# A change to a kernel

A Trainium2 kernel in raw Bass. Each change is traced through the code before it is run; then its result is given, and at the end why.

## The inputs

From the reference program:

~~~python
D_MODEL = 1024
BATCH = 1
SEQ = 256
DEPTH = 2
N_CONV_LAYERS = DEPTH // 2
N_ATTN_LAYERS = DEPTH - N_CONV_LAYERS
CONV_WIDTH = 3
HEAD_DIM = 64
N_HEADS = D_MODEL // HEAD_DIM
BRANCHES = ((128, 1), (512, 4), (2048, 16))
N_BRANCHES = len(BRANCHES)
Q_WIDTH = N_BRANCHES * N_HEADS * HEAD_DIM
D_FF = -(-8 * D_MODEL // (3 * 256)) * 256
ROPE_THETA = 10000.0
RMS_EPS = 1e-6
NEG_INF = -1e30
DEPTH_2 = 1
ATTN_HEADS = 8
HEAD_DIM_2 = D_MODEL // 16
ATTN_WIDTH = ATTN_HEADS * HEAD_DIM_2
ROPE_DIM = HEAD_DIM_2 // 4
ROPE_THETA_2 = 500000.0
MOBA_BLOCK = 256
MOBA_TOP_K = 3
QUERY_CHUNK = 64
POOL_WINDOWS = (2, 4, 8, 16)
POOL_GROUPS = len(POOL_WINDOWS)
POOL_WIDTH = D_MODEL // 2
POOL_GROUP_DIM = POOL_WIDTH // POOL_GROUPS
N_BRANCHES_2 = 2
IN_WIDTH = 3 * ATTN_WIDTH + POOL_WIDTH + N_BRANCHES_2 * D_MODEL
D_FF_2 = 2816
EPS = 1e-6
NEG_INF_2 = -1e30
_drawn_inputs = setup_inputs
def setup_inputs(seed=0):
    out = dict(first_inputs(seed))
    for name, value in second_inputs(seed + 1).items():
        if name != "x":
            out[name + "_2"] = value
    return out
def setup_inputs(seed=0):
    import zlib
    import numpy as np
    out = dict(_drawn_inputs(seed))
    spreads = {}
    factors = {'norm_mix_g_2': 8.0,
     'b_gate_2': 6.418,
     'q_norm_g_2': 8.0,
     'k_norm_g_2': 8.0,
     'pool_scale_2': 2.897,
     'norm_ffn_g_2': 7.173,
     'conv_b_2': 7.83}
    for name, (base, spread) in spreads.items():
        noise = np.random.default_rng([zlib.crc32(name.encode()), seed]).standard_normal(out[name].shape)
        drawn = base * np.exp(spread * noise) if base else spread * noise
        out[name] = __import__('jax').numpy.asarray(drawn.astype(out[name].dtype))
    for name, factor in factors.items():
        out[name] = (out[name] * factor).astype(out[name].dtype)
    return out
~~~

## The kernel

This version passes the check below. Parts that the changes do not touch are left out, as marked.

~~~python
from contextlib import ExitStack
import numpy as np
import concourse.bass as bass
from concourse import mybir
F32 = mybir.dt.float32
F32R = mybir.dt.float32r
BF16 = mybir.dt.bfloat16
I32 = mybir.dt.int32
ALU = mybir.AluOpType
ACT = mybir.ActivationFunctionType
AX = mybir.AxisListType
ds = bass.ds
P = 128
D = 1024
T = 256
# ... lines 16 to 22 left out
NEG = -1e30
# ... lines 24 to 36 left out
class Phase:
    def __init__(self, name, count, kt, cols, pieces, loops=0, empty_last=False, banked=True):
        self.name, self.count, self.cols, self.pieces = name, count, cols, pieces
        self.kts = kt if isinstance(kt, tuple) else (kt,) * 4
# ... lines 41 to 55 left out
def build(nc, a, out):
# ... lines 57 to 59 left out
    with ctx:
# ... lines 61 to 73 left out
        SLOT = 3072
# ... lines 75 to 95 left out
        cos = at("cos", [P, T], F32)
        sin = at("sin", [P, T], F32)
# ... lines 98 to 121 left out
        qkT = at("qkT", [P, 6, T], F32, e + 8192)
# ... lines 123 to 125 left out
        rot_s = at("rot_s", [P, 3, 2, T], F32, names["w_lo"][0] + SLOT * 4)
        rot_x = at("rot_x", [P, 2, T], F32, names["w_lo"][0] + SLOT * 4 + 6144)
        rot_t = at("rot_t", [P, 2, T], F32, names["w_lo"][0] + SLOT * 4 + 8192)
# ... lines 129 to 151 left out
        ps = ctx.enter_context(nc.psum_tensor("ps", [P, 8, 512], F32))
# ... lines 153 to 203 left out
        for ph in phases:
# ... lines 205 to 248 left out
        qk_summed_up = sem("qk_summed_up")
        qk_swapped = sem("qk_swapped")
        low_copied = sem("low_copied")
        parity_turned = sem("parity_turned")
        roped = sem("roped")
        qk_turned = sem("qk_turned")
# ... lines 255 to 271 left out
        def slot(t, s, ph, j=0):
# ... lines 273 to 308 left out
        after = {"conv_out": 1, "down0": 2, "w_o": 3, "down1": 4, "w_out2": 5, "down2": 6}
# ... lines 310 to 339 left out
        rparity = small[:, 42:44]
        def by_parity(t):
            return t.rearrange("p (b c) -> p c b", c=2)
        def by_token(t):
            return t[:].unsqueeze(1).to_broadcast([P, 2, T])
# ... lines 345 to 348 left out
        def run(eng, ph, body, chain=None, per=0, peel=0):
# ... lines 350 to 364 left out
        def wait_emptied(eng, ph, j, i, back=0):
            n = ph.n0 + j - back
            if isinstance(i, int):
# ... lines 368 to 375 left out
        def raw_level(ph, j, i, h_):
            n = ph.n0 + j
            if isinstance(i, int):
# ... lines 379 to 389 left out
        def ahead(ph, j, i, split, by):
            if isinstance(i, int):
# ... lines 392 to 418 left out
        def _(sp):
            def load(ph, j, i):
                n = ph.n(j, i)
                late = (ph.empty_last and (not isinstance(i, int) or i > 0)) or (ph.name == "w_o" and j < 2)
                for part in range(2):
# ... lines 424 to 427 left out
                    elif not isinstance(i, int) or n >= 2:
# ... lines 429 to 444 left out
            def load_post(bi):
                if bi == 1:
                    sp.wait_ge(up_set, 4)
                elif bi == 3:
                    sp.wait_ge(roped, ROPES)
# ... lines 450 to 483 left out
        def _(pe):
            def ready(ph, j, i, bank=True):
                pe.wait_ge(lo_ready, ph.n2(j, i) + 2)
                n = ph.n0 + j + (4 * i if isinstance(i, int) else 0)
                if bank and (used[n] > 0 or not isinstance(i, int)):
                    pe.wait_ge(emptied[n % 4], used[n] if isinstance(i, int) else i + used[n])
            def feature_major(ph, j, hi, lo, bank=None, kt=None, k0=0, signal=True, tile=None, middle=None):
# ... lines 491 to 494 left out
                for m in range(ph.cols // P):
# ... lines 496 to 498 left out
                    for k in range(kt):
                        if tile and m == 0:
                            tile(k)
                        low = lo[k // 4][:, k % 4, :] if isinstance(lo, list) else lo[:, k, :]
# ... lines 503 to 541 left out
            def tokens(ph, j, t, ks, bank, hi, lo, k0=0, first=False, last=False, tile=None):
# ... lines 543 to 545 left out
                for k in ks:
                    if tile:
                        tile(k0 + k)
                    low = lo[(k0 + k) // 4][:, (k0 + k) % 4, tok(t)] if isinstance(lo, list) else lo[:, k0 + k, tok(t)]
# ... lines 550 to 666 left out
            def turn_parity():
# ... lines 668 to 672 left out
                ins.then_inc(parity_turned, 1)
# ... lines 674 to 683 left out
            def attn_step(i, project, attend):
                ph, q = by_name["qkv"], i - 1
                first = isinstance(i, int) and i == 0
                tail = isinstance(i, int) and i == 8
                second = isinstance(i, int) and i == 1
                banks = TILE_BANK_0
                def score():
                    if isinstance(i, int) and i == 1:
                        pe.wait_ge(v_stored, 1)
                    pe.wait_ge(roped, q * 3 + 3)
                    for qt in range(2):
                        for g in range(3):
                            k = slice(0, T) if g == 0 else tok(qt)
                            for hh in range(2):
                                f = slice(hh * HD, (hh + 1) * HD)
                                o0 = S_AT + hh * 1024 + qt * 512 + (0, 256, 384)[g]
                                ins = nc.tensor.matmul(flat[:, o0:o0 + k.stop - k.start], qkT[f, g, tok(qt)], qkT[f, 3 + g, k],
                                                       start=True, stop=True, skip_group_check=True)
                                if (qt, g) == (1, 2):
                                    ins.then_inc(scored, 1)
                def turn_p():
                    pe.wait_ge(max_set, q * 2 + 2)
                    if not (isinstance(i, int) and i == 1):
                        pe.wait_ge(o_stored, q)
                    for hh in range(2):
                        pe.wait_ge(prob_set, q * 2 + (hh + 1))
                        for qt in range(2):
                            for block in range(4):
                                s0, d0 = hh * 1024 + qt * 512 + block * P, S_AT + hh * 1024 + block * T + qt * P
                                ins = nc.tensor.transpose(flat[:, d0:d0 + P], prob[:, s0:s0 + P], ident[:])
                    ins.then_inc(prob_turned, 1)
                def value(q):
                    pe.wait_ge(prob_stored, q + 1)
                    pe.wait_ge(v_stored, q + 1)
                    for g in range(3):
                        for kt in range(2):
                            for hh in range(2):
                                f = slice(hh * HD, (hh + 1) * HD)
                                p0 = hh * 1024 + ((kt * T) if g == 0 else (g + 1) * T + kt * P)
                                o0 = O_AT if g == 0 else O_AT + kt * P
                                w = T if g == 0 else P
                                ins = nc.tensor.matmul(flat[f, o0:o0 + w], v_tok[:, kt, g * P + hh * HD:g * P + (hh + 1) * HD],
                                                       prob[:, p0:p0 + w], start=(g == 0 and kt == 0), stop=(g == 2),
                                                       skip_group_check=True)
                    ins.then_inc(head_done, 1)
                def turn_raw(w):
                    pe.wait_ge(raw_copied, 3 + w)
                    for t in range(2):
                        for g in range(3):
                            c = (w * 3 + g) * T + t * P
                            ins = nc.tensor.transpose(flat[:, c:c + P], qk_raw[:, 2 * w + t, g * P:(g + 1) * P], ident[:])
                    ins.then_inc(qk_turned, 1)
                def project_tile(m):
                    j, g, bank = m // 3, m % 3, m % 3
# ... lines 738 to 748 stand in the diff
                    ins.then_inc(product_done if g == 2 else tile_done, 1)
# ... lines 750 to 756 stand in the diff
                        token_major(ph, 2, 1, V_BANK[1], x_hi, x_lo, signal=2, parity=True)
                def out_tiles(j, t, ks, first=False, last=False):
                    return tokens(by_name["w_o"], j, t, ks, Y_BANK[3][t][j % 2], m_hi, m_lo, k0=j // 2 * 4, first=first,
                                  last=last)
                if first:
                    ready(ph, 0, i, bank=False)
                    tokens_high(ph, 0, 0, range(KD), banks[0], m_hi, 2)
                    turn_x(2, 1, 0)
                    tokens_low(ph, 0, 0, range(4), banks[0], m_lo, 2)
                    turn_x(2, 1, 1)
                    tokens_low(ph, 0, 0, range(4, KD), banks[0], m_lo, 2).then_inc(tile_done, 1)
                    tokens_hi_weights(ph, 1, 0, range(KD), banks[2], x_hi, x_lo, 2, 1)
                    tokens_lo_weights(ph, 1, 0, range(KD), banks[2], x_hi).then_inc(tile_done, 1)
                    tokens_high(ph, 0, 1, range(KD), banks[1], m_hi, 2)
                    tokens_low(ph, 0, 1, range(KD), banks[1], m_lo, 2).then_inc(product_done, 1)
                    token_major(ph, 1, 1, banks[3], x_hi, x_lo, signal=1, tile=tile_in(2, 1, 1))
                    ready(ph, 2, i, bank=False)
# ... lines 774 to 781 stand in the diff
                    score()
# ... lines 783 to 789 stand in the diff
                    pe.wait_ge(lo_ready, w.n2(2, 0) + 1)
                    out_tiles(2, 0, range(2))
                    turn_p()
                    out_tiles(1, 0, range(4), first=True)
                    value(q)
# ... lines 795 to 802 stand in the diff
                        project_tile(0)
                        project_tile(1)
                    project_tile(2)
                    project_tile(3)
                    turn_p()
                    project_tile(4)
                    project_tile(5)
                    value_tile(0)
                    value_tile(1)
            def hybrid_turn(r):
                bk = qk_chunk(r) % 4
                pe.wait_ge(roped, ROPES + r + 1)
                for t in range(2):
                    for w in range(2):
                        ins = nc.tensor.transpose(ps[:, bk + 4 * t, w * P:(w + 1) * P], qk[:, t, w * P:(w + 1) * P],
                                                  ident[:])
                ins.then_inc(qk_turned, 1)
            def pair_scores(r):
                if r > 0:
                    pe.wait_ge(prob_stored, PAIRS + 2 * r)
                for qt in range(2):
                    c, w = tok(qt), P * (qt + 1)
                    for hh in range(2):
                        f = slice(hh * HD, (hh + 1) * HD)
                        ins = nc.tensor.matmul(ps[:, PAIR_S[hh], qt * P:qt * P + w], qk2[f, 0, r, c], qk2[f, 1, r, 0:w],
                                               start=True, stop=True, skip_group_check=True)
                        if qt == 1:
                            ins.then_inc(scored, 1)
            def pair_turn(r):
                for hh in range(2):
                    pe.wait_ge(prob_set, HEADS + 2 * r + hh + 1)
                    turn_probs(prob2[:, hh], PAIR_S[hh] * 512, 1)
# ... lines 835 to 857 left out
            def emit(ph):
# ... lines 859 to 867 left out
                elif name in ("up0", "up1"):
# ... lines 869 to 881 left out
                    def body(j, i):
                        first = isinstance(i, int) and i == 0 and j < 2
# ... lines 884 to 889 left out
                        for t in range(2):
                            ins = tokens(ph, j, t, range(4), 2 * p + t, x_hi, x_lo, k0=k0, first=(k0 == 0), last=(k0 > 0))
                            if k0 and t == 0:
                                ins.then_inc(pair_a_done, 1)
                                turn_pair(ph, i * 2 + (p - 1), 1 - p, guard=not (isinstance(i, int) and i * 2 + p < 3))
                        ins.then_inc(product_done, 1)
                    run(pe, ph, body, peel=1)
                elif name == "up2":
                    def body(j, i):
                        if isinstance(i, int) and i == 0 and j < 2:
# ... lines 900 to 1074 left out
        def _(act):
            def split(ph, j, i, parts=(0, 1)):
                n, s = ph.n(j, i), (ph.n0 + j) % 4
                for part in parts:
                    r, src = raw_slot(ph, j, part)
                    act.wait_ge(raw_in[r], raw_level(ph, j, i, part))
                    if part == 0 and (not isinstance(i, int) or n >= 4):
                        act.wait_ge(product_done, n - 3)
                    a, b = ph.part(j, part)
                    nc.scalar.activation(w_hi[:, s, a * ph.cols:b * ph.cols], src, ACT.Copy)\
                        .then_inc(hi_ready, 3 if part and ph.empty_last and j == 2 else 1)
# ... lines 1086 to 1158 left out
            for half in range(2):
# ... lines 1160 to 1163 left out
                split(phases[0], 0, 0, parts=(half,))
# ... lines 1165 to 1180 left out
            def hidden_high(ph, u, p, i):
                act.wait_ge(act_turned, u + (pair0[ph.name] + 1))
                nc.scalar.activation(a_hi[:, ds(i * 4 + 2 * p, 2), :], ps[:, 4 + p, :].rearrange("p (m t) -> p m t", m=2),
                                     ACT.Copy).then_inc(mid_hi, 1)
            def up_body(ph):
                bi = {"up0": 1, "up1": 3}[ph.name]
                def body(j, i):
                    p = j // 2
                    u = i * 2 + p
                    first = isinstance(i, int) and u == 0
                    early = isinstance(i, int) and u < 3
# ... lines 1192 to 1196 left out
                    else:
# ... lines 1198 to 1200 left out
                        silu(ph, u, p, 0, i, guard=not (isinstance(i, int) and u < 2))
# ... lines 1202 to 1204 left out
            def last_high(ph, u):
                act.wait_ge(mid_ready, 4 + u + 1)
                nc.scalar.activation(a_hi[:, ds(u * 2, 2), :], mid[:, 0], ACT.Copy).then_inc(mid_hi, 1)
            def up_conv_body(ph):
                def body(j, i):
                    first = isinstance(i, int) and i + j == 0
# ... lines 1211 to 1214 left out
                    for m in range(2):
                        f = i * 4 + (j // 2 * 2 + j % 2 * KF + m)
                        ins = nc.scalar.activation(gate[:, j % 2, m, :], scaled[:, j % 2, m, :], ACT.Identity,
                                                   bias=vec[:, ds(f + col["conv_b_2"], 1)],
                                                   scale=vec[:, ds(f + col["conv_w_2_2"], 1)])
                    ins.then_inc(conv_base, 1)
                    if j % 2 == 0 and not first:
                        last_high(ph, u - 1)
                    if j % 2 == 1:
                        act.wait_ge(taps_done, i * 4 + j)
                        nc.scalar.activation(flat2(gate[:, 0]), flat2(gate[:, 0]), ACT.Silu).then_inc(silu_done, 1)
                    ahead(ph, j, i, split, 3)
                return body
            def softmax_exp(src, spans, c, at_):
                act.wait_ge(max_set, c + 1)
                for t, cols in enumerate(spans):
                    nc.scalar.activation(src[:, cols], src[:, cols], ACT.Exp, bias=small[:, at_[1] + t:at_[1] + t + 1],
                                         scale=QSCALE, accum_out=small[:, at_[2] + t:at_[2] + t + 1]).then_inc(exped, 1)
            def attn_step(i, project, attend, last=False):
                ph, q = by_name["qkv"], i - 1
                tail, w_o_ = not project, by_name["w_o"]
                def exps():
                    for hh in range(2):
                        c = hh * 1024
                        softmax_exp(prob[:, c:c + 1024], (slice(0, 512), slice(512, 1024)), q * 2 + hh, SOFT2[hh])
                def turned():
                    act.wait_ge(prob_turned, q + 1)
                    nc.scalar.activation(prob[:], flat[:, S_AT:S_AT + 2048], ACT.Copy).then_inc(prob_stored, 1)
                def copy_low(m):
                    if m % 3 == 2:
                        act.wait_ge(product_done, ph.n(m // 3, i) + 1)
                    else:
                        act.wait_ge(tile_done, i * 5 + (m // 3 * 2 + m % 3 - 1))
# ... lines 1248 to 1259 stand in the diff
                        split(*next_chunk(ph, ph.count + j))
                    else:
                        split(ph, j, i + 1)
                def store_y():
                    act.wait_ge(head_done, q)
                    nc.scalar.activation(by_parity(y[:, ds(q - 1, 1), :].rearrange("p o t -> p (o t)")),
                                         flat[:, O_AT:O_AT + T].rearrange("p (c b) -> p c b", c=2), ACT.Copy)\
                        .then_inc(o_stored, 1)
                if tail:
                    split(w_o_, 2, 0)
                    store_y()
                    exps()
                    act.wait_ge(o_stored, 7)
                    nc.scalar.activation(m_hi[:, 6, :], y[:, 6, :], ACT.Copy).then_inc(o_hi, 1)
                    act.wait_ge(lo_ready, 2 * w_o_.n0)
                    split(w_o_, 3, 0)
                    warm(3)
                    turned()
                    act.wait_ge(head_done, PAIRS)
                    nc.scalar.activation(by_parity(m_hi[:, 7, :]), flat[:, O_AT:O_AT + T].rearrange("p (c b) -> p c b", c=2),
# ... lines 1280 to 1289 stand in the diff
                    if not second:
                        store_y()
# ... lines 1292 to 1302 stand in the diff
                    copy_low(3)
                    if last:
                        act.wait_ge(product_done, ph.n(0, i) + 1)
                        act.wait_ge(o_stored, 6)
                        nc.scalar.activation(flat2(m_hi[:, 0:6, :]), flat2(y[:, 0:6, :]), ACT.Copy).then_inc(o_hi, 6)
                    swap(1)
                    turned()
                    copy_low(4)
                    copy_low(5)
                    swap(2)
                    split_next(1)
            def hybrid_part(what, k):
                if what == "square":
                    bk = qk_chunk(k) % 4
                    act.wait_ge(product_done, qk_chunk(k) + 1)
                    if k > 0:
                        act.wait_ge(qk_summed, k)
                    if k == 0:
                        act.wait_ge(col_set, 2 * 4 + 2)
                    for t in range(2):
                        ins = nc.scalar.activation(acc[:, t, :], ps[:, bk + 4 * t, 0:256], ACT.Square,
                                                   scale=rcol[:, t:t + 1])
                    ins.then_inc(qk_squared, 1)
                elif what == "root":
                    act.wait_ge(qk_summed, k + 1)
                    nc.scalar.activation(small[:, 16:24], small[:, 8:16], ACT.Sqrt, bias=small[:, 0:1],
                                         scale=1.0 / HD).then_inc(qk_rooted, 1)
                elif what == "store":
                    bk = qk_chunk(k) % 4
                    act.wait_ge(qk_turned, TURNS + k + 1)
                    act.wait_ge(v_stored, 8 + k + 1)
                    for t in range(2):
                        ins = nc.scalar.activation(qk2[:, :, k, tok(t)],
                                                   ps[:, bk + 4 * t, 0:256].rearrange("p (w c) -> p w c", w=2), ACT.Copy)
# ... lines 1337 to 1340 left out
                elif what == "turned":
                    for hh in range(2):
                        act.wait_ge(prob_turned, PAIRS + 2 * k + hh + 1)
                        nc.scalar.activation(probT2[:, hh], ps[:, PAIR_S[hh], 0:384], ACT.Copy).then_inc(prob_stored, 1)
                else:
                    act.wait_ge(head_done, PAIRS + 2 * k + 2)
                    nc.scalar.activation(t_hi[:, k, :], ps[:, PAIR_O, 0:T], ACT.Copy).then_inc(o_hi, 1)
# ... lines 1348 to 1351 left out
            def emit(ph):
                name = ph.name
                if name == "conv_in":
                    for l in range(ph.count):
                        i, r, s = l // 3, l % 3, (ph.n0 + l) % 4
                        ahead(ph, l % 4, l // 4, split, 3)
                        if r == 0:
# ... lines 1359 to 1361 left out
                            nc.scalar.activation(flat2(gate[:, i % 2]), ps[:, s, :], ACT.Copy)\
                                .then_inc(emptied[s], 1)
                        if l == 5:
                            act.wait_ge(angle_set, 1)
                            nc.scalar.activation(sin[:], turns[:], ACT.Sin).then_inc(table_set, 1)
                            nc.scalar.activation(cos[:], ang[:], ACT.Sin).then_inc(table_set, 1)
                        if r == 2:
                            wait_emptied(act, ph, l % 4, l // 4)
                            nc.scalar.activation(a_hi[:, 2 * i:2 * i + 2, :], mid[:, i % 2], ACT.Copy)\
# ... lines 1371 to 1415 left out
                elif name == "qkv2b":
                    for r in (2, 3):
# ... lines 1418 to 1421 left out
                        if r == 3:
                            act.wait_ge(pooled, 1)
                            nc.scalar.activation(t_hi[:], u_pad[:, :, 16:], ACT.Copy).then_inc(pool_hi, 1)
# ... lines 1425 to 1453 left out
                elif name == "branches":
# ... lines 1455 to 1457 left out
                    for j in range(4):
# ... lines 1459 to 1462 left out
                        nc.scalar.activation(mix_hi[:, 2 * j:2 * j + 2, :], mid[:, j % 2], ACT.Copy).then_inc(mid_hi, 1)
# ... lines 1464 to 1486 left out
        def _(dve):
            link = Chain(dve, v_seq)
            def split(ph, j, i, parts=(0, 1)):
                s = (ph.n0 + j) % 4
                two = ph.empty_last and j == 2
                for part in parts:
                    r, src = raw_slot(ph, j, part)
                    dve.wait_ge(hi_ready, ph.n2(j, i) + (part + 1))
                    a, b = ph.part(j, part)
                    c = slice(a * ph.cols, b * ph.cols)
                    nc.vector.tensor_tensor(w_lo[:, s, c], src, w_hi[:, s, c], ALU.subtract)\
                        .then_inc(lo_ready, 3 if part and two else 1)
# ... lines 1499 to 1510 left out
            def gain_y(bi, t, half):
# ... lines 1512 to 1516 left out
                if half == 0:
                    nc.vector.tensor_scalar(small[:, 68 + t:69 + t], small[:, 64 + t:65 + t], 1.0 / D, EPS, ALU.mult,
                                            ALU.add).then_inc(bias_set, 1)
            def residual(bi, t):
                dve.wait_ge(y_rooted, 2 * (bi - 1) + t + 1)
                link(nc.vector.reciprocal(small[:, 72 + t:73 + t], small[:, 70 + t:71 + t]))
                for half in range(2):
                    c = half_cols(half)
                    nc.vector.scalar_tensor_tensor(out=h[:, t, c], in0=yg[:, t, c], scalar=small[:, 72 + t:73 + t],
                                                   in1=h[:, t, c], op0=ALU.mult, op1=ALU.add).then_inc(h_set, 1)
# ... lines 1527 to 1535 left out
            def scale_tables():
                dve.wait_ge(table_set, 2)
                nc.vector.tensor_tensor(cos[:], cos[:], rstd[:], ALU.mult)
                link(nc.vector.tensor_tensor(sin[:], sin[:], rstd[:], ALU.mult))
            def set_diag(bi):
                dve.wait_ge(col_set, 2 * bi + 2)
                for t in range(2):
                    ins = nc.vector.tensor_scalar(diag[bi][:, t, :], ident[:], rcol[:, t:t + 1], None, ALU.mult)
                ins.then_inc(diag_set, 1)
            def set_row(bi):
                dve.wait_ge(row_done, ROW_INDEX[bi] + 1)
                link(nc.vector.tensor_copy(rstd[:], ps[:, ROW_BANK[bi], 0:T]))
            def boundary(bi, prev):
# ... lines 1549 to 1564 left out
                if bi == 4:
                    set_diag(bi)
# ... lines 1567 to 1571 left out
            for half in range(2):
                for k in range(4 * half, 4 * half + 4):
                    low_pair(0, k, 4 + k // 2)
                split(phases[0], 0, 0, parts=(half,))
# ... lines 1576 to 1578 left out
            set_diag(0)
            def angles():
                dve.wait_ge(const_in, N_CONST)
                link(nc.vector.tensor_copy(pos_f[:], pos_i[:]))
                link(nc.vector.tensor_scalar(ang[:], pos_f[:], invf[:, 0:1], None, ALU.mult))
                link(nc.vector.tensor_scalar(turns[:], ang[:], 1.0 / (2 * np.pi), ROUND, ALU.mult, ALU.add))
                link(nc.vector.tensor_scalar(turns[:], turns[:], ROUND, None, ALU.subtract))
                for part in TWO_PI_PARTS:
                    link(nc.vector.scalar_tensor_tensor(out=ang[:], in0=turns[:], scalar=-part, in1=ang[:],
                                                        op0=ALU.mult, op1=ALU.add))
                link(nc.vector.tensor_scalar(turns[:], ang[:], PI_SAFE, -PI_SAFE, ALU.min, ALU.max))
                link(nc.vector.tensor_scalar(ang[:], ang[:], float(np.pi / 2), None, ALU.add))
                link(nc.vector.tensor_scalar(wrap[:], ang[:], float(np.pi), -2 * float(np.pi), ALU.is_gt, ALU.mult))
                link(nc.vector.tensor_tensor(ang[:], ang[:], wrap[:], ALU.add))
# ... lines 1593 to 1604 left out
            def up_body(ph):
                bi = {"up0": 1, "up1": 3}[ph.name]
                def body(j, i):
                    p = j // 2
                    u = i * 2 + p
                    first = isinstance(i, int) and u == 0
# ... lines 1611 to 1623 left out
            def up_conv_body(ph):
                def body(j, i):
                    first = isinstance(i, int) and i == 0 and j < 2
# ... lines 1627 to 1630 left out
                    nc.vector.tensor_tensor(scaled[:, j % 2], ps[:, s, :].rearrange("p (m t) -> p m t", m=2),
                                            by_token(rstd), ALU.mult).then_inc(emptied[s], 1)
# ... lines 1633 to 1636 left out
                    for back in (1, 2):
                        for m in range(2):
                            f = i * 4 + (j // 2 * 2 + j % 2 * KF + m + (2 - back) * 2 * KF)
                            o = gate[:, j % 2, m, back:T]
                            ins = nc.vector.scalar_tensor_tensor(
                                out=o, in0=scaled[:, j % 2, m, 0:T - back],
                                scalar=vec[:, ds(f + col["conv_w_2_01"], 1)], in1=o, op0=ALU.mult, op1=ALU.add)
                        if back == 1:
                            link(ins)
                    ins.then_inc(taps_done, 1)
                return body
            def masked_max(src, mask, parts, c, at_):
                dve.wait_ge(scored, c + 1)
                if not isinstance(c, int):
                    nc.vector.memset(small[:, 40:41], 0.0)
                for t, (cols, ps0) in enumerate(parts):
                    w = cols.stop - cols.start
                    ins = nc.vector.tensor_tensor_reduce(src[:, cols], flat[:, ps0:ps0 + w], mask[:, cols], 1.0,
                                                         -3.0e38, ALU.add, ALU.max, small[:, at_[0] + t:at_[0] + t + 1])
                link(ins)
                nc.vector.tensor_scalar(small[:, at_[1]:at_[1] + 2], small[:, at_[0]:at_[0] + 2], -QSCALE, None, ALU.mult)\
                    .then_inc(max_set, 1)
            def normalise(src, spans, c, at_):
                dve.wait_ge(exped, c * 2 + 2)
                link(nc.vector.reciprocal(small[:, at_[3]:at_[3] + 2], small[:, at_[2]:at_[2] + 2]))
                for t, cols in enumerate(spans):
                    ins = nc.vector.tensor_scalar(src[:, cols], src[:, cols], small[:, at_[3] + t:at_[3] + t + 1], None,
                                                  ALU.mult)
                ins.then_inc(prob_set, 1)
            def copy_raw(n, bank):
                w, t = n // 2, n % 2
                if t == 0:
                    dve.wait_ge(tile_done, w + 1)
# ... lines 1670 to 1686 stand in the diff
                nc.vector.tensor_tensor(qkT[:, 2 * n:2 * n + 2, :].rearrange("p j (c b) -> p j c b", c=2),
                                        rot_t[:].rearrange("p j (b c) -> p j c b", c=2),
                                        rot_x[:].rearrange("p j (b c) -> p j c b", c=2), ALU.add).then_inc(roped, 1)
            def attn_step(i, project, attend, last=False):
                ph, q, w_o_ = by_name["qkv"], i - 1, by_name["w_o"]
                banks = TILE_BANK_0
                def max_of(hh):
                    c = hh * 1024
                    masked_max(prob[:, c:c + 1024], mask3, ((slice(0, 512), S_AT + c), (slice(512, 1024), S_AT + c + 512)),
                               q * 2 + hh, SOFT2[hh])
                def scale(hh):
                    c = hh * 1024
                    normalise(prob[:, c:c + 1024], (slice(0, 512), slice(512, 1024)), q * 2 + hh, SOFT2[hh])
                def split_next(j):
                    if last:
                        split(*next_chunk(ph, ph.count + j))
                    else:
                        split(ph, j, i + 1)
                def store_v(t):
                    if t == 0:
                        dve.wait_ge(tile_done, q * 5 + 3)
                        if not (isinstance(i, int) and i == 1):
                            dve.wait_ge(head_done, q)
                    else:
                        dve.wait_ge(product_done, ph.n(3, q) + 1)
                    v_bank = TILE_BANK_0[4 + t] if isinstance(i, int) and i == 1 else V_BANK[t]
                    nc.vector.tensor_scalar(v_tok[:, t, :], ps[:, v_bank, 0:384], rparity[:, t:t + 1], None, ALU.mult)\
                        .then_inc(v_stored if t else va_stored, 1)
                if not project:
                    split(w_o_, 2, 0, parts=(0,))
                    store_v(0)
                    store_v(1)
                    max_of(0)
                    max_of(1)
                    scale(0)
                    scale(1)
                    output_low(6, 7)
                    split(w_o_, 2, 0, parts=(1,))
                    split(w_o_, 3, 0)
                    dve.wait_ge(o_hi, KD)
                    nc.vector.tensor_tensor(by_parity(m_lo[:, 7, :]), flat[:, O_AT:O_AT + T].rearrange("p (c b) -> p c b", c=2),
# ... lines 1728 to 1765 stand in the diff
                    sum_tile(i, 3)
                    split_next(0)
                    rope(i, 1)
                    sum_tile(i, 4)
                    if last:
                        output_low(0, 6)
                    sum_tile(i, 5)
                    rope(i, 2)
                    split_next(1)
            def output_low(k0, k1):
                dve.wait_ge(o_hi, k1)
                nc.vector.tensor_tensor(flat2(m_lo[:, k0:k1, :]), flat2(y[:, k0:k1, :]), flat2(m_hi[:, k0:k1, :]),
                                        ALU.subtract).then_inc(o_split, k1 - k0)
            def hybrid_qkv(r):
                bk = qk_chunk(r) % 4
                dve.wait_ge(qk_squared, r + 1)
                nc.vector.tensor_reduce(small[:, 8:16], acc[:].rearrange("p t (g c) -> p (t g) c", c=HD), AX.X, ALU.add)\
                    .then_inc(qk_summed, 1)
                dve.wait_ge(qk_rooted, r + 1)
                link(nc.vector.reciprocal(small[:, 24:32], small[:, 16:24]))
                if r > 0:
                    dve.wait_ge(qk_turned, TURNS + r)
                q4 = qk[:].rearrange("p t (g c) -> p t g c", c=HD)
                inv = small[:, 24:32].rearrange("p (t g) -> p t g", t=2)
                link(nc.vector.tensor_tensor(inv, inv, rcol.unsqueeze(2).to_broadcast([P, 2, 4]), ALU.mult))
                inv = inv.unsqueeze(3).to_broadcast([P, 2, 4, HD])
                for t in range(2):
                    ins = nc.vector.tensor_scalar(v2[:, t, r, :], ps[:, bk + 4 * t, 256:384], rcol[:, t:t + 1], None,
                                                  ALU.mult)
                ins.then_inc(v_stored, 1)
                for t in range(2):
                    ins = nc.vector.tensor_tensor(q4[:, t], ps[:, bk + 4 * t, 0:256].rearrange("p (g c) -> p g c", c=HD),
                                                  inv[:, t], ALU.mult)
                link(ins)
# ... lines 1800 to 1802 left out
                link(ins)
# ... lines 1804 to 1807 left out
                link(nc.vector.tensor_tensor(turn_b[:, :, :, 8:16], q4[:, :, :, 0:8], table(24, 8), ALU.mult))
                nc.vector.tensor_tensor(q4[:, :, :, 0:16], turn_a[:], turn_b[:], ALU.add).then_inc(roped, 1)
            def gate_logits(ph, l, k0):
                s = (ph.n0 + l) % 4
                dve.wait_ge(product_done, ph.n0 + l + 1)
                nc.vector.tensor_tensor(gates[:, k0:k0 + 2, :], ps[:, s, :].rearrange("p (m t) -> p m t", m=2),
                                        by_token(rstd), ALU.mult).then_inc(emptied[s], 1)
# ... lines 1815 to 1830 left out
            def add_y(bi, t, half):
                wait_y(dve, bi, t, half)
                c = half_cols(half)
                nc.vector.tensor_tensor(h[:, t, c], h[:, t, c], ps[:, Y_BANK[bi][t][half], :], ALU.add)\
# ... lines 1835 to 1838 left out
            def emit(ph):
                name = ph.name
                if name == "conv_in":
                    for l in range(ph.count):
                        i, r, s = l // 3, l % 3, (ph.n0 + l) % 4
                        ahead(ph, l % 4, l // 4, split, 2)
                        if l == 1:
                            set_row(0)
                            link(nc.vector.tensor_tensor(r_sq[:], rstd[:], rstd[:], ALU.mult))
                        if r == 1:
# ... lines 1849 to 1855 left out
                            nc.vector.tensor_tensor(up[:, :, 2:], up[:, :, 2:], by_token(r_sq), ALU.mult)\
# ... lines 1857 to 1861 left out
                            link(ins)
                            for tap in (1, 0):
                                for m in range(2):
                                    ins = nc.vector.scalar_tensor_tensor(
                                        out=cv[:, m, :], in0=up[:, m, tap:tap + T],
                                        scalar=v("conv_w", 8 * tap + 2 * i + m), in1=cv[:, m, :],
                                        op0=ALU.mult, op1=ALU.add)
                                link(ins)
                            link(nc.vector.tensor_tensor(cv[:], cv[:], by_token(rstd), ALU.mult))
# ... lines 1871 to 1883 left out
                elif name == "up2":
                    run(dve, ph, up_conv_body(ph), link, 4, peel=1)
# ... lines 1886 to 1901 left out
                elif name == "qkv":
                    attn_step(0, True, False)
                    attn_step(1, True, True)
                    with dve.Fori(2, 7) as i:
                        link.enter(i, 7, first=2)
                        attn_step(i, True, True)
                        link.leave(5)
# ... lines 1909 to 1915 left out
                elif name == "pool_in":
                    for l in range(2):
# ... lines 1918 to 1925 left out
                        nc.vector.tensor_tensor(u_pad[:, 2 * l:2 * l + 2, 16:],
                                                ps[:, s, :].rearrange("p (m t) -> p m t", m=2), by_token(rstd),
# ... lines 1928 to 1967 left out
                elif name == "branches":
                    for j in range(4):
# ... lines 1970 to 1981 left out
                        nc.vector.tensor_tensor(flat2(mid[:, j % 2]), flat2(mid[:, j % 2]), flat2(gate[:, j % 2]),
                                                ALU.add).then_inc(mid_ready, 1)
                elif name == "w_out2":
# ... lines 1985 to 1997 left out
                    set_diag(5)
# ... lines 1999 to 2015 left out
        def _(pool):
# ... lines 2017 to 2031 left out
            def pool_windows():
                W = T + 16
                s2, s4, s8, s16 = s_win
                step(nc.gpsimd.tensor_tensor(s2[:, :, 1:W], u_pad[:, :, 1:W], u_pad[:, :, 0:W - 1], ALU.add))
                step(nc.gpsimd.tensor_tensor(s4[:, :, 3:W], s2[:, 1:4, 3:W], s2[:, 1:4, 1:W - 2], ALU.add))
                step(nc.gpsimd.tensor_tensor(s8[:, :, 7:W], s4[:, 1:3, 7:W], s4[:, 1:3, 3:W - 4], ALU.add))
                step(nc.gpsimd.tensor_tensor(s16[:, :, 15:W], s8[:, 1:2, 15:W], s8[:, 1:2, 7:W - 8], ALU.add))
# ... lines 2039 to 2071 left out
def constants():
# ... lines 2073 to 2077 left out
    parts = [np.where((k <= q) & (q - k <= w) & ((q - k) % d == 0), 0.0, NEG).astype(np.float32)[by_parity][:, by_parity]
             for w, d in BRANCHES]
    mask3 = np.concatenate([p[c, 0:T] if g == 0 else p[c, c] for c in (slice(0, P), slice(P, T))
                            for g, p in enumerate(parts)], axis=1)
# ... lines 2082 to 2088 left out
    c, s = np.cos(ang), np.sin(ang)
# ... lines 2090 to 2114 left out
~~~

## The check

Each version is built for the chip and then run in the instruction-level simulator with its race detector on. The run must end, and the outputs must be finite and agree with the reference within bounds. A version can fail by a data race, a semaphore race, a deadlock, NaN or inf, wrong values, a read of memory that it has not written, or a refusal by the build. The simulator fills memory that was never written with NaN and refuses most reads of bytes that still belong to an earlier tile.

## Change 1, to the kernel above

~~~diff
--- before.py
+++ after.py
@@ -738,11 +738,11 @@
                     if g == 0:
                         ready(ph, j, i, bank=False)
                     if m >= 3:
-                        pe.wait_ge(qk_summed_up, i * 6 + (m - 2))
+                        pe.wait_ge(qk_summed_up, i * 6 + (m - 8))
                     elif second:
-                        pe.wait_ge(qk_summed_up, 2 * m + 2)
+                        pe.wait_ge(roped, m + 1)
                     elif m == 2:
-                        pe.wait_ge(qk_summed_up, i * 6)
+                        pe.wait_ge(qk_summed_up, i * 6 - 6)
                     else:
                         pe.wait_ge(v_stored if m else va_stored, i)
                     ins = feature_tile(ph, j, g, bank, x_both if j else m_both)
@@ -750,7 +750,7 @@
                 def value_tile(t):
                     if t == 0:
                         ready(ph, 2, i, bank=False)
-                    pe.wait_ge(qk_summed_up, i * 6 + (4 + t))
+                    pe.wait_ge(qk_summed_up, i * 6 + (t - 2))
                     if t == 0:
                         token_major(ph, 2, 0, V_BANK[0], x_hi, x_lo, signal=1, done=tile_done, parity=True)
                     else:
@@ -774,8 +774,8 @@
                     row(2)
                     turn_parity()
                     turn_raw(0)
+                    turn_raw(1)
                     token_major(ph, 2, 0, banks[4], x_hi, x_lo, signal=1, done=tile_done, parity=True)
-                    turn_raw(1)
                     token_major(ph, 2, 1, banks[5], x_hi, x_lo, signal=2, parity=True)
                 elif tail:
                     value(q - 1)
@@ -783,7 +783,7 @@
                     w = by_name["w_o"]
                     pe.wait_ge(o_split, 6)
                     pe.wait_ge(v_stored, 8)
-                    pe.wait_ge(qk_summed_up, 6 * 8)
+                    pe.wait_ge(qk_summed_up, 6 * 7)
                     pe.wait_ge(lo_ready, w.n2(0, 0) + 2)
                     out_tiles(0, 0, range(4), first=True)
                     out_tiles(0, 1, range(4), first=True).then_inc(product_done, 1)
@@ -795,8 +795,8 @@
                 else:
                     if second:
                         project_tile(0)
+                        score()
                         project_tile(1)
-                        score()
                     else:
                         value(q - 1)
                         score()
@@ -1248,12 +1248,18 @@
                     act.wait_ge(roped, i * 3 + (m // 2 - 2))
                     nc.scalar.activation(rot_s[:, m // 2, m % 2, :], ps[:, m % 3, T:2 * T], ACT.Copy).then_inc(low_copied, 1)
                 def swap(n):
-                    act.wait_ge(qk_summed_up, i * 6 + (2 * n + 2))
-                    if not (isinstance(i, int) and i == 0 and n == 0):
-                        act.wait_ge(roped, i * 3 + n)
+                    act.wait_ge(qk_summed_up, i * 6 + (2 * n - 4))
+                    act.wait_ge(roped, i * 3 + n)
                     for f in range(0, P, 32):
                         o = f ^ 32
                         ins = nc.scalar.activation(rot_x[f:f + 32, :, :], rot_s[o:o + 32, n, :, :], ACT.Copy)
+                    ins.then_inc(qk_swapped, 1)
+                def swap_turned(n):
+                    act.wait_ge(qk_turned, 1 if n == 0 else 2)
+                    for f in range(0, P, 32):
+                        o = f ^ 32
+                        ins = nc.scalar.activation(rot_s[f:f + 32, n, :, :],
+                                                   ps[o:o + 32, n, :].rearrange("p (j t) -> p j t", j=2), ACT.Copy)
                     ins.then_inc(qk_swapped, 1)
                 def split_next(j):
                     if last:
@@ -1280,10 +1286,9 @@
                                          ACT.Copy).then_inc(o_hi, 1)
                 elif not attend:
                     split_next(0)
-                    swap(0)
                     split_next(1)
-                    swap(1)
-                    swap(2)
+                    for n in range(3):
+                        swap_turned(n)
                 else:
                     second = isinstance(i, int) and i == 1
                     split(ph, 2, i, parts=(0,))
@@ -1292,11 +1297,10 @@
                     split(ph, 2, i, parts=(1,))
                     if second:
                         copy_low(0)
-                        copy_low(1)
                     exps()
                     if not second:
                         copy_low(0)
-                        copy_low(1)
+                    copy_low(1)
                     swap(0)
                     copy_low(2)
                     split_next(0)
@@ -1670,17 +1674,23 @@
                 else:
                     dve.wait_ge(product_done, by_name["qkv"].n(w, 0) + 1)
                 nc.vector.tensor_copy(qk_raw[:, n, :], ps[:, bank, 0:384]).then_inc(raw_copied, 1)
-            def copy_turned(n):
+            def rope_turned(n):
                 dve.wait_ge(qk_turned, 1 if n == 0 else 2)
-                nc.vector.tensor_copy(rot_s[:, n].rearrange("p j t -> p (j t)"), ps[:, n, :]).then_inc(qk_summed_up, 2)
+                if n > 0:
+                    dve.wait_ge(roped, n)
+                nc.vector.tensor_tensor(rot_t[:], ps[:, n, :].rearrange("p (j t) -> p j t", j=2), by_token(cos), ALU.mult)
+                dve.wait_ge(qk_swapped, n + 1)
+                link(nc.vector.tensor_tensor(rot_s[:, n], rot_s[:, n], by_token(sin), ALU.mult))
+                nc.vector.tensor_tensor(qkT[:, 2 * n:2 * n + 2, :].rearrange("p j (c b) -> p j c b", c=2),
+                                        rot_t[:].rearrange("p j (b c) -> p j c b", c=2),
+                                        rot_s[:, n].rearrange("p j (b c) -> p j c b", c=2), ALU.add).then_inc(roped, 1)
             def sum_tile(i, m):
                 dve.wait_ge(low_copied, i * 6 + (m - 5))
                 nc.vector.tensor_tensor(rot_s[:, m // 2, m % 2, :], ps[:, m % 3, 0:T], rot_s[:, m // 2, m % 2, :], ALU.add)\
                     .then_inc(qk_summed_up, 1)
             def rope(i, n):
-                dve.wait_ge(qk_summed_up, i * 6 + (2 * n + 2))
-                if not (isinstance(i, int) and i == 0 and n == 0):
-                    dve.wait_ge(roped, i * 3 + n)
+                dve.wait_ge(qk_summed_up, i * 6 + (2 * n - 4))
+                dve.wait_ge(roped, i * 3 + n)
                 nc.vector.tensor_tensor(rot_t[:], rot_s[:, n], by_token(cos), ALU.mult)
                 dve.wait_ge(qk_swapped, i * 3 + (n + 1))
                 link(nc.vector.tensor_tensor(rot_x[:], rot_x[:], by_token(sin), ALU.mult))
@@ -1728,38 +1738,39 @@
                                             by_parity(m_hi[:, 7, :]), ALU.subtract)\
                         .then_inc(o_split, 1)
                 elif not attend:
-                    for n in (0, 2, 1):
-                        copy_raw(n, banks[n])
+                    copy_raw(0, banks[0])
+                    copy_raw(2, banks[2])
+                    set_diag(2)
+                    copy_raw(1, banks[1])
                     split(ph, 2, i)
-                    set_diag(2)
                     copy_raw(3, banks[3])
-                    copy_turned(0)
+                    dve.wait_ge(parity_turned, 1)
                     set_row(2)
+                    link(nc.vector.tensor_copy(rparity, ps[:, 7, T:T + 2]))
                     scale_tables()
                     split_next(0)
-                    rope(i, 0)
-                    copy_turned(1)
-                    copy_turned(2)
-                    dve.wait_ge(parity_turned, 1)
-                    link(nc.vector.tensor_copy(rparity, ps[:, 7, T:T + 2]))
-                    rope(i, 1)
-                    rope(i, 2)
+                    for n in range(3):
+                        rope_turned(n)
                 else:
                     second = isinstance(i, int) and i == 1
                     store_v(0)
                     store_v(1)
                     if second:
-                        split(ph, 1, i)
+                        split(ph, 1, i, parts=(0,))
                         sum_tile(i, 0)
-                        sum_tile(i, 1)
                     max_of(0)
                     max_of(1)
-                    split(ph, 2, i, parts=(0,))
-                    if not second:
+                    if second:
+                        split(ph, 1, i, parts=(1,))
+                    else:
+                        split(ph, 2, i, parts=(0,))
                         sum_tile(i, 0)
                         sum_tile(i, 1)
                     scale(0)
                     scale(1)
+                    if second:
+                        sum_tile(i, 1)
+                        split(ph, 2, i, parts=(0,))
                     rope(i, 0)
                     sum_tile(i, 2)
                     split(ph, 2, i, parts=(1,))
~~~

### Trace

1. The hunks, in diff order.
 - `project_tile`: `qk_summed_up` thresholds drop by 6; at i=1, m<3 waits on `roped`.
 - `value_tile`: threshold drops by 6.
 - PE i=0: `turn_raw(1)` moves before `token_major(ph, 2, 0, ...)`.
 - PE tail: 48 becomes 42.
 - PE i=1: `score()` moves between `project_tile(0)` and `project_tile(1)`.
 - ACT: `swap` has new thresholds; new `swap_turned` reads PSUM banks 0–2 and writes `rot_s`; i=0 uses it; `copy_low(1)` at i=1 moves after `exps()`.
 - DVE: `rope_turned` replaces `copy_turned`, reading banks 0–2 and `rot_s`, writing `rot_t`, `rot_s` and `qkT`; thresholds shift; i=0 and i=1 are reordered.

2. `qk_summed_up` values. The old i=0 gave three increments of 2, which are now gone, so only `sum_tile` counts: six per trip for i=1..7.
 - At i=1, `project_tile(3)` waits for 1+5-5 = `6 + (3 - 8)` = 1, which is `sum_tile(1,0)` freeing bank 0. m=4 waits for 2 and m=5 for 3.
 - `value_tile(0)` waits for 4, the sum of m=3 in bank 0; `value_tile(1)` waits for 5.
 - At i=2, m=2 waits for 6, the end of trip 1. At i=7, m=5 waits for 39, the third sum of that trip. The tail waits for 42 = 6·7.
 - `swap` and `rope` at i=1, n=0 wait for 2, and at n=2 for 6. The whole family is consistent.

3. `roped` and `qk_swapped`. Trip 0 still gives three of each, through `rope_turned` and `swap_turned`. At i=1, `swap(0)` and `rope(1,0)` wait for `roped` 3, and `rope` waits for `qk_swapped` 4, the first swap of trip 1. `score()` at q=0 waits for `roped` 3. The counts fit, and `qk_turned` still ends the trip at 2.

4. Layout of the turned data. `c = (w * 3 + g) * T + t * P` puts w=0 in columns 0–767 and w=1 in 768–1535. Bank 0 is complete at `qk_turned` 1; banks 1 and 2 are complete at 2. Both new helpers use `1 if n == 0 else 2`. While PE fills banks 1 and 2, only bank 0 may be read. No write meets a read there.

5. Do ACT and DVE read one bank together? `swap_turned(n)` and the first multiply of `rope_turned(n)` both read bank n and only share the `qk_turned` wait. Nothing orders those two reads. The Trainium skill's PSUM page says that two engines reading one bank and quadrant at once also raise a collision on silicon. The bytes are not written by either, so there is no data hazard between them. Whether the detector of the check counts read against read is not shown by the printed lines. This stays an open risk.

6. Values in `rope_turned`. `rot_t` is data·cos. `rot_s[:, n]` receives partitions `o = f ^ 32` of the same bank, then is multiplied by sin and added. That is the old swap followed by the old sum, with `rot_s` in place of `rot_x`. The first multiply has one PSUM operand and one SBUF operand, and the ACT slices start at multiples of 32, so the operands are legal.

7. Reuse of `rot_t` and `rot_s`. For n>0 `dve.wait_ge(roped, n)` precedes the overwrite of `rot_t`. The `rot_s` product is linked before the add. ACT writes `rot_s[:, n]` before `qk_swapped` n+1, on which DVE waits. At i=1 `copy_low(0)` waits for `roped` 1 before it overwrites `rot_s[:, 0]`; `copy_low(2)` waits for 2 and m=4 for 3. Closed by `act.wait_ge(roped, i * 3 + (m // 2 - 2))`.
 `rot_s` shares bytes with `w_lo`. Its first write still follows `qk_turned` 1, behind PE's earlier matmuls, as the removed DVE copy did.

8. Bank reuse at i=1. `project_tile(0)` waits for `roped` 1; that follows DVE's read of bank 0 and, through `qk_swapped` 1, ACT's read of it. m=1 waits for 2 and m=2 for 3. Each bank's two readers are covered by its wait.

9. DVE at i=0. The copies run 0, 2, `set_diag(2)`, 1, then the split, then 3. PE's `turn_raw(0)` needs `raw_copied` 3 and `turn_raw(1)` needs 4. `copy_raw(3)` needs the product of chunk (1,0), issued before `row(2)`. `row(2)` needs `diag_set`, now earlier. The source of `col_set` is left out; the printed PE lines show no wait on `raw_copied` before `turn_raw`, so no cycle is visible.
 `dve.wait_ge(parity_turned, 1)` now stands ahead of `set_row(2)`, replacing the order that the removed `copy_turned(0)` gave. The row's own wait stays inside `set_row`. `scale_tables` precedes the first use of the scaled tables.

10. Can i=1 deadlock?
 - PE: tile 0 (`roped` 1, `lo_ready` from the trip-0 `split_next(0)`), then `score` (`v_stored` 1, `roped` 3), tile 1, tile 2, tile 3.
 - ACT: `copy_low(0)` needs `tile_done` 5-1 = 4, since trip 0 gives 3. Then `exps`, then `copy_low(1)` at `tile_done` 5.
 - DVE: half of chunk 1's split, `sum_tile(0)` after `low_copied` 1, both maxima after `score`, then the second half. That half raises `lo_ready` for tile 3's `ready`. `scale` follows `exps`, and `sum_tile(1)` needs `low_copied` 2.
 - Tile 3 needs only `qk_summed_up` 1, `turn_p` needs the two `scale` results, and tile 4 needs 2. `rope(1,0)` needs `swap(0)`, which comes after `copy_low(1)` and `qk_summed_up` 2. Every chain advances.

11. Chunk 2 at i=1. DVE splits part 0 after `sum_tile(1)`, and part 1 still follows `sum_tile(2)`. `value_tile(0)` takes it through `ready(ph, 2, i, bank=False)` after tile 5, so the later place only delays it.

12. Overwrite of `qkT` by `rope(1,0)`. It follows both `max_of` calls, hence `scored` 2, which is PE's last score matmul. No reader remains.

13. Loop bookkeeping. A looped DVE trip has two links from maxima, two from normalising and three from ropes: 7, the figure in `link.enter(i, 7, first=2)`. The loop body keeps its form, since every reorder lies under `second` or `not attend`.

14. Weighing. Counts, bank reuse and the trip-1 chain all close. The riskiest new access is `swap_turned` reading bank n beside `rope_turned`. Against later writes it is closed by `dve.wait_ge(qk_swapped, n + 1)` ahead of `roped`; against DVE's read only the read-read bank rule remains. No data dependence is violated, so the forecast is a pass, with a bank conflict as the main alternative.

Verdict before the run: it passes the check (chance of passing: 71 in 100).

### Result

The version failed with a data race.

~~~text
PsumBankConflict: PSUM bank conflict (core 0): DVE READ(ps) and the earlier Activation READ(ps) both use PSUM bank 0, partitions 0-31, and nothing orders them: the earlier instruction is Activation instruction #233 and engine DVE is only synchronized with Activation instructions through #229.
Prior Instruction I-6853 : ACT Activation out=[dt.float32@rot_s_95_set+49152:[[1536, 32], [1, 512]]] in=[dt.float32@ps_set:[[4096, 32], [1, 512]], 0, 1, 0] func=ActivationFunctionType.Copy 
Current Instruction I-8625 : DVE TensorTensor wait:S[qk_turned]>=1 out=[dt.float32@rot_t_97_set:[[512, 128], [1, 512]]] in=[dt.float32@ps_set:[[4096, 128], [1, 512]], dt.float32@cos_65_set:[[256, 128], [0, 2], [1, 256]]] op=AluOpType.mult 
~~~

## Why change 1 failed

Another version passed the same check. Against the failing version:

~~~diff
--- before.py
+++ after.py
@@ -1675,11 +1675,10 @@
                     dve.wait_ge(product_done, by_name["qkv"].n(w, 0) + 1)
                 nc.vector.tensor_copy(qk_raw[:, n, :], ps[:, bank, 0:384]).then_inc(raw_copied, 1)
             def rope_turned(n):
-                dve.wait_ge(qk_turned, 1 if n == 0 else 2)
+                dve.wait_ge(qk_swapped, n + 1)
                 if n > 0:
                     dve.wait_ge(roped, n)
                 nc.vector.tensor_tensor(rot_t[:], ps[:, n, :].rearrange("p (j t) -> p j t", j=2), by_token(cos), ALU.mult)
-                dve.wait_ge(qk_swapped, n + 1)
                 link(nc.vector.tensor_tensor(rot_s[:, n], rot_s[:, n], by_token(sin), ALU.mult))
                 nc.vector.tensor_tensor(qkT[:, 2 * n:2 * n + 2, :].rearrange("p j (c b) -> p j c b", c=2),
                                         rot_t[:].rearrange("p j (b c) -> p j c b", c=2),
~~~

The new i=0 path has two engines read the same PSUM bank. `swap_turned(n)` on ACT starts after `act.wait_ge(qk_turned, 1 if n == 0 else 2)` and reads `ps[o:o + 32, n, :]`. The first multiply of `rope_turned(n)` on DVE starts after the same threshold of `qk_turned` and reads all partitions of `ps[:, n, :]`. The wait on `qk_swapped` stands only after that multiply, so it orders the second DVE instruction, not the first.

The message names this pair for n=0. ACT reads bank 0, partitions 0-31; its output offset 49152 is 32 rows of 1536, so f=32 and o=0. The DVE TensorTensor carries only `wait:S[qk_turned]>=1`.

The repair puts `dve.wait_ge(qk_swapped, n + 1)` first. `qk_swapped` is raised by the last of the four ACT copies, so DVE reads bank n after ACT has left it. That is a cure, and `qk_turned` is still covered through ACT's own wait.

The deciding rule is in the message, and the Trainium skill's PSUM page agrees: two engines on one bank and quadrant collide, ScalarE and VectorE reads included. There colliding readers mostly got wrong data, so on a chip the values read could be wrong if the two reads overlap in time (not run).

The trace in hindsight. Step 5 found the exact pair and that only the `qk_turned` wait is shared, then went wrong: "there is no data hazard between them", and whether the detector counts two reads was left "an open risk". The PSUM page says more than the collision that step 5 cited: colliding readers mostly receive wrong data. The check's data-race outcome also includes a PSUM bank conflict. The position of the `qk_swapped` wait, after the first multiply, showed the missing order before the run.

Step 14 then let "No data dependence is violated" outweigh that finding. Its claim that the swap wait closes the access covers only later writes, as step 8 rightly shows for bank reuse.

In the passing kernel `copy_turned` on DVE was the sole reader of these turned banks, and ACT's `swap` read the SBUF copy `rot_s`, so the two never met in PSUM. The threshold recounts of steps 2, 3, 10 and 13 hold against the printed lines.

To carry over. When a change makes a second engine read a PSUM bank directly, check that a semaphore orders the two engines' accesses to that bank and quadrant, even when both only read. A wait placed after the first read does not count.
